# A change to a kernel

A Trainium2 kernel in raw Bass. Each change is traced through the code before it is run; then its result is given, and at the end why.

## The inputs

From the reference program:

~~~python
D_MODEL = 1024
BATCH = 1
SEQ = 512
DEPTH = 2
DEC_BATCH = 8
DEC_SEQ = 4
PAST_LEN = 4096
PAGE_SIZE = 128
N_EVEN = (DEPTH + 1) // 2
N_ODD = DEPTH // 2
RMS_EPS = 1e-6
NEG_INF = -1e30
FORCE_SCORE = 1e30
POOL_WIDTH = D_MODEL // 2
POOL_WINDOWS = (2, 4, 8, 16)
N_POOL_GROUPS = len(POOL_WINDOWS)
POOL_GROUP = POOL_WIDTH // N_POOL_GROUPS
POOL_STATE = max(POOL_WINDOWS) - 1
HEAD_DIM = 64
NSA_HEADS = (D_MODEL - POOL_WIDTH) // HEAD_DIM
NSA_KV_HEADS = 2
NSA_WIDTH = NSA_HEADS * HEAD_DIM
KV_COLS = NSA_KV_HEADS * HEAD_DIM
CMP_BLOCK = 32
CMP_STRIDE = 16
CMP_RATIO = CMP_BLOCK // CMP_STRIDE
SEL_BLOCK = 64
SEL_PER_STRIDE = SEL_BLOCK // CMP_STRIDE
SEL_TOPK = 16
WINDOW = 512
Q_BLOCK = 128
SEL_Q_CHUNK = 32
EVEN_IN = POOL_WIDTH + NSA_WIDTH + 6 * KV_COLS + 3 * NSA_HEADS
LRU_WIDTH = D_MODEL
LRU_BLOCKS = 4
LRU_BLOCK = LRU_WIDTH // LRU_BLOCKS
CONV_WIDTH = 4
LRU_C = 8.0
N_MEM = 256
XATTN_HEADS = 4
XATTN_HEAD_DIM = D_MODEL // XATTN_HEADS
~~~

The reference program's inputs, by name, type and shape:

~~~text
x_prompt: float32 [1, 512, 1024]
mem_prompt: float32 [1, 256, 1024]
x_sample: float32 [8, 4, 1024]
state_pool: float32 [1, 8, 15, 512]
cache_cmp_k: float32 [320, 1, 128, 2, 64]
cache_cmp_v: float32 [320, 1, 128, 2, 64]
cache_slc_k: float32 [320, 1, 128, 2, 64]
cache_slc_v: float32 [320, 1, 128, 2, 64]
cache_win_k: float32 [1, 8, 512, 2, 64]
cache_win_v: float32 [1, 8, 512, 2, 64]
state_lru_h: float32 [1, 8, 1024]
state_lru_conv: float32 [1, 8, 3, 1024]
cache_mem_k: float32 [2, 8, 256, 4, 256]
cache_mem_v: float32 [2, 8, 256, 4, 256]
page_table: int32 [8, 32]
norm_gain: float32 [2, 6, 1024]
mem_norm_gain: float32 [2, 1024]
w_in_even: float32 [1, 1024, 1816]
pool_w: float32 [1, 4, 128, 128]
pool_scale: float32 [1, 512]
w_cmp_k: float32 [1, 2, 64, 64]
w_cmp_v: float32 [1, 2, 64, 64]
w_out_even: float32 [1, 1024, 1024]
w_in_odd: float32 [1, 1024, 2048]
conv_w: float32 [1, 4, 1024]
conv_b: float32 [1, 1024]
lru_wa: float32 [1, 4, 256, 256]
lru_ba: float32 [1, 1024]
lru_wx: float32 [1, 4, 256, 256]
lru_bx: float32 [1, 1024]
lru_lambda: float32 [1, 1024]
w_out_odd: float32 [1, 1024, 1024]
w_xq: float32 [2, 1024, 1024]
w_xk: float32 [2, 1024, 1024]
w_xv: float32 [2, 1024, 1024]
w_xo: float32 [2, 1024, 1024]
w_ffn_gate: float32 [2, 1024, 2816]
w_ffn_up: float32 [2, 1024, 2816]
w_ffn_down: float32 [2, 2816, 1024]
~~~

## The kernel

This version passes the check below. Parts that the changes do not touch are left out, as marked.

~~~python
from contextlib import ExitStack
import numpy as np
import concourse.bass as bass
from concourse import mybir
F32 = mybir.dt.float32
F32R = mybir.dt.float32r
I32 = mybir.dt.int32
U32 = mybir.dt.uint32
ALU = mybir.AluOpType
ACT = mybir.ActivationFunctionType
AXX = mybir.AxisListType.X
P = 128
D = 1024
KC = D // P
TP = 512
NB, NT = 8, 4
TS = NB * NT
T = TP + TS
# ... lines 19 to 37 left out
NC = 4
# ... lines 39 to 41 left out
def _segments():
    at = 0
    for name, blocks, tiles in [
        ("w_in", NIN, 8), ("w_out0", 8, 8), ("mk0", 8, 8), ("mv0", 8, 8), ("xq0", 8, 8), ("xo0", 8, 8),
# ... lines 46 to 48 left out
    ]:
        WSEG[name] = (at, blocks, tiles)
        at += blocks
    return at
# ... lines 53 to 57 left out
INNER = {"w_out0": "mem0", "xq0": "xat0", "ffn0": "ffn_0", "w_in1a": "mix1",
# ... lines 59 to 68 left out
def _accumulators():
    n = 1
    ACC["s_mix0"] = 0
    for m in range(NIN):
# ... lines 73 to 75 left out
        elif m >= 2:
# ... lines 77 to 81 left out
    for i, (kind, k) in enumerate(FIRST):
        ACC[kind, k] = n + i
    n += len(FIRST)
    def place(name, k):
        nonlocal n
        ACC[name] = n
        n += k
        if name in INNER:
            ACC["s_" + INNER[name]] = ACC[name] + stats_at(name)
            n += 1
    for l in range(2):
        if l == 1:
            for name, k in (("w_in1a", 8), ("lru", 16), ("w_in1b", 8)):
                place(name, k)
        for name, k in [(f"w_out{l}", 8), (f"s_pmix{l}", 1), (f"mk{l}", 8), (f"mv{l}", 2), (f"xq{l}", 8), (f"xo{l}", 8),
                        (f"s_pxat{l}", 1), (f"ffn{l}", 2 * FC), (f"down{l}", 8), (f"s_pffn{l}", 1)]:
            place(name, k)
    return n
NACC = _accumulators()
def acc_of(name, i):
    return ACC[name] + i + (name in INNER and i >= stats_at(name))
PER = {"mv": 4, "down": DB}
def _consumer(b):
    for name, (b0, k, _) in WSEG.items():
        if b0 <= b < b0 + k:
            i = b - b0
            if name == "w_in":
                return ACC["in", i]
            if name == "lru":
                return ACC["lru"] + 4 * i + 3
            if name[:-1] in PER:
                return ACC[name] + i // PER[name[:-1]]
            return acc_of(name, i)
    raise ValueError(b)
PARTS = {b: n for n, b in enumerate(
    b for name, (b0, k, _) in WSEG.items() if name[:-1] in PER
    for b in range(b0, b0 + k) if (b - b0) % PER[name[:-1]] < PER[name[:-1]] - 1)}
SPLIT = [b for name, (b0, k, _) in WSEG.items() if name not in ("w_in", "lru") for b in range(b0, b0 + k)]
NSPLIT = {b: n for n, b in enumerate(SPLIT)}
TILES = [("cmp", b, kv, h) for b in range(NB) for kv in "kv" for h in range(2)]
for _hb in range(2):
    if not _hb:
        TILES += [("win", 0, "k", 0)]
    TILES += [("slc", 4 * _hb + j, "k", h) for h in range(2) for j in range(4)]
    TILES += [("win", _hb, "v", 0)]
    if not _hb:
        TILES += [("win", 1, "k", 0)]
    TILES += [("slc", 4 * _hb + j, "v", h) for h in range(2) for j in range(4)]
MEMK = [2 * q + e for e in range(2) for q in range(4)]
for _l in range(2):
    TILES += [(f"mem{_l}", b, "k", 0) for b in MEMK]
    TILES += [(f"mem{_l}", b, "v", 0) for b in range(NB)]
# ... lines 134 to 140 stand in the diff
BEFORE = []
def _places():
    last = {}
    turns = {}
    n0 = TILE["win", 0, "k", 0]
    for n, (kind, *_) in enumerate(TILES):
# ... lines 147 to 153 stand in the diff
        BEFORE.append(last.get(s))
        last[s] = n
_places()
CONST = {}
def _constants():
    parts = []
    at = 0
    def put(name, a):
        nonlocal at
        a = np.asarray(a, np.float32).reshape(P, -1)
        CONST[name] = (at, a.shape[1])
        parts.append(a)
        at += a.shape[1]
    p = np.arange(P)
    put("ident", np.eye(P))
    put("ones", np.ones((P, P)))
    put("causal", np.where(p[None, :] > p[:, None], NEG, 0.0))
    a = np.zeros((2, P, NSUB))
    for s in range(NSUB):
        for i in (s, s - 1):
            if 0 <= i < NSUB - 1:
                a[s // P, s % P, i] = 1.0 / 32.0
    put("pair", a.transpose(1, 0, 2))
    t = (np.arange(4)[None, :] * P + p[:, None])[:, :, None]
    i = np.arange(32)[None, None, :]
    put("cmpbias", np.where((i * 16 + 31 <= t) & (i < 31), 0.0, NEG))
    put("anyblock", (p >= 31).astype(np.float32))
    j, g, c, tt = p // 32, p // 16 % 2, p // 4 % 4, p % 4
    key = np.arange(TS)
    for hb in range(2):
        own = (key[None, :] // 4 == 4 * hb + j[:, None]) & (key[None, :] % 4 <= tt[:, None])
        put(f"newbias{hb}", np.where(own, 0.0, NEG))
        put(f"rep{hb}", np.pad((key[:, None] == (16 * hb + 4 * j + tt)[None, :]).astype(np.float32), ((0, 96), (0, 0))))
    put("oldbias", np.where(np.arange(4)[None, :] <= tt[:, None], NEG, 0.0))
    put("headmask", np.repeat(np.arange(8)[None, :] == (4 * g + c)[:, None], 3, axis=1))
    same = (j[:, None] == j[None, :]) & (g[:, None] == g[None, :]) & (tt[:, None] == tt[None, :])
    put("heads", same)
    fix = np.ones((4, 16))
    for k, w in enumerate(POOLW):
        fix[k, :w] = w / np.minimum(np.arange(w) + 1.0, w)
    put("poolfix", np.broadcast_to(fix.reshape(1, -1), (P, 64)))
    put("subrow", (p % 8))
    return np.concatenate(parts, axis=1)
CONSTANTS = _constants()
PARAM = {"gain": 0, "memgain": 96, "poolscale": 112, "convw": 116, "convb": 148, "ba": 156, "bx": 164, "lam": 172}
NPARAM = 180
def decoder_step(nc, a, w, o):
    with ExitStack() as ctx:
        def sb(name, shape, dt=F32):
            return ctx.enter_context(nc.sbuf_tensor(name, shape, dt))
        def sb_both(name, shape):
            at = -(-nc.sbuf_base // 32) * 32
            t = sb(name, shape)
            r = nc.alloc_sbuf_tensor_at(name + "_r", shape, F32R, offset=at)
            assert nc.sbuf_base == at + 4 * int(np.prod(shape[1:]))
            return t, r
        sems = {}
        def S(name):
            if name not in sems:
                sems[name] = ctx.enter_context(nc.semaphore(name))
            return sems[name]
# ... lines 215 to 218 left out
        mc, mc_r = sb_both("mc", [P, KC * T + NC * 2048])
# ... lines 220 to 222 left out
        whi_f, whi = sb_both("whi", [P, 2, KB * P])
        cring = mc[:, KC * T:KC * T + NC * 2048].rearrange("p (s n) -> p s n", s=NC)
# ... lines 225 to 240 left out
        def C(name):
            at, n = CONST[name]
            return cst[:, at:at + n]
# ... lines 244 to 313 left out
        mixr = mc_r[:, 0:KC * T].rearrange("p (c t) -> p c t", c=KC)
        yb = mc[:, KC * T:2 * KC * T].rearrange("p (c t) -> p c t", c=KC)
        cv = [mc[:, 2 * KC * T + q * CEX:2 * KC * T + (q + 1) * CEX] for q in range(2)]
        uprow = kstore[:, :, :].rearrange("p b n -> p (b n)")[:, 0:2 * T].rearrange("p (b t) -> p b t", b=2)
        th = [big[:, 16, :], big[:, 17, :], mc[:, 2 * KC * T:2 * KC * T + T], mc[:, 2 * KC * T + T:2 * KC * T + 2 * T]]
        lsp = spb[:, 0:8]
        lsn = spb[:, 8:16]
        ident = C("ident")
        accp = [ps[:, 2 * q:2 * q + 2, 0:H] for q in range(4)]
        ready = [S(f"acc_ready{q}") for q in range(4)]
        drained = [S(f"acc_drained{q}") for q in range(4)]
        wfull = [S(f"weights_full{s}") for s in range(NSLOT)]
        cfull = [S(f"cache_full{s}") for s in range(NC + XC + XW)]
        cplace = [cring[:, s, :] for s in range(NC)] + [
            big[:, Q:Q + 4, :].rearrange("p c t -> p (c t)")[:, 0:2048], flat[:, 1280:3328]]
        def acc_free(e, g, i=0):
            if g >= 4:
                e.wait_ge(drained[g % 4], i + g // 4)
        def acc_done(e, g, i=0):
            e.wait_ge(ready[g % 4], i + (g // 4 + 1))
        def acc_emptied(e, g, i=0):
            e.wait_ge(drained[g % 4], i + (g // 4 + 1))
        def weights_in(e, b, i=0):
            e.wait_ge(wfull[b % NSLOT], 16 * i + 16 * (b // NSLOT + 1))
        def block_used(e, b, i=0):
            if b in PARTS:
                e.wait_ge(S("part_used"), PARTS[b] + 1)
            else:
                acc_done(e, _consumer(b), i)
        def F(ap):
            return ap.bitcast(F32)
        def block_at(b, tiles):
            return (wring[:, b % NSLOT, 0:tiles * P], wring_r[:, b % NSLOT, 0:tiles * P],
                    whi[:, NSPLIT[b] % 2, 0:tiles * P])
        def tiles_of(b):
            for l in range(2):
                b0, k, _ = WSEG[f"down{l}"]
                if b0 <= b < b0 + k and (b - b0) % DB == DB - 1:
                    return FC - KB * (DB - 1)
            return KB
        def tile_in(e, *t):
            n = TILE[t]
            e.wait_ge(cfull[PLACE[n]], 16 * TURN[n])
            return place_of(n)
        def s_places(hb, hd, q):
            src = ps[:, 6 * hb + hd // 2, (hd % 2) * 256:(hd % 2) * 256 + 256].rearrange("p (d j r) -> p d j r", d=2, j=2)
            dst = mix[:, 2 * hd:2 * hd + 2, TP + 16 * hb:TP + 16 * hb + 16].rearrange("p d (j r) -> p d j r", j=2)
            return dst[:, :, :, 4 * q:4 * q + 4], src[:, :, :, 48 * q + 4 * hd:48 * q + 4 * hd + 4]
        def place_of(n):
            s = PLACE[n]
            if s == NC + XC and TILES[n][0] in ("win", "slc"):
# ... lines 365 to 370 stand in the diff
                return mc[:, (s - NC) * 2048:(s - NC) * 2048 + 2048]
            return cplace[s]
        def sample(ap):
            return ap.rearrange("p (b t) -> p b t", b=NB)
        block = ctx.enter_context(nc.Block())
        @block.sync
        def _(sp):
            for c in range(4):
                if c == 1:
                    sp.dma_start(x[:, :, TP:T], a["xs"]).then_inc(S("xs_loaded"), 16)
                sp.dma_start(x[:, 2 * c:2 * c + 2, 0:TP], a["xp"][:, 2 * c:2 * c + 2, :]).then_inc(S(f"x_loaded{c}"), 16)
            sp.dma_start(par[:, :], a["param"]).then_inc(S("const_loaded"), 16)
            sp.dma_start(cst[:, :], a["const"]).then_inc(S("const_loaded"), 16)
            sp.dma_start(poolw_sb, a["poolw"]).then_inc(S("small_loaded"), 16)
            sp.dma_start(wcmp_sb, a["wcmp"]).then_inc(S("small_loaded"), 16)
            sp.dma_start(lh0[:, :, :], a["lruh"]).then_inc(S("small_loaded"), 16)
            def load(name):
                b0, k, tiles = WSEG[name]
                dst = [wring[:, s, :] for s in range(NSLOT)]
                looped = k == 2 * FC
                for i in range(8 if looped else k):
                    b = b0 + i
                    if b >= NSLOT:
                        block_used(sp, b - NSLOT)
                    n = tiles_of(b) * P
# ... lines 396 to 406 stand in the diff
                        sp.dma_start(cext[:, :, 3 + TP:CEX], a["lruconv"]).then_inc(S("conv_past"), 16)
                if looped:
                    with sp.Fori(0, k // 4 - 2) as i:
                        for j in range(4):
                            acc_done(sp, _consumer(b0 + 4 + j), i)
                            s = (b0 + j) % NSLOT
                            sp.dma_start(dst[s], w[name][4 * i + (8 + j)]).then_inc(wfull[s], 16)
            for name in WSEG:
                load(name)
            for name, n in (("out_pool", 1), ("out_kv", 6), ("win_copied", 3), ("out_mem", 4), ("out_conv", 2),
                            ("out_y", 8), ("out_lru", 1)):
                sp.wait_ge(S(name), 16 * n)
        @block.gpsimd
        def _(pool):
            pool.dma_start(idx[:, :], a["pages"]).then_inc(S("pages_loaded"), 16)
            pool.memset(epsc[:, :], EPS).then_inc(S("pool_set"), 1)
            pool.memset(ext, 0.0).then_inc(S("pool_set"), 1)
            pool.memset(qbd, 0.0).then_inc(S("pool_set"), 1)
            pool.wait_ge(S("pool_set"), 2)
            pool.dma_start(ext[:, :, 16 + TP:EXT], a["poolpast"]).then_inc(S("pool_past"), 16)
            def tile_used(n):
                kind, b, kv, hh = TILES[n]
                if kind == "cmp":
                    pool.wait_ge(S("cmp_used"), n + 1)
                elif kind == "win":
                    pool.wait_ge(S("sw_sc" if kv == "k" else "sw_pv"), b + 1)
                elif kind == "slc" and kv == "k":
                    pool.wait_ge(S("kt_tr"), 32 * (b // 4) + 4 * (4 * hh + 3) + b % 4 + 1)
                elif kind == "slc":
                    pool.wait_ge(S("sv_used"), 8 * (b // 4) + 4 * hh + b % 4 + 1)
                else:
                    at_ = MEMK.index(b) if kv == "k" else b
                    pool.wait_ge(S("mk_used" if kv == "k" else "mv_used"), 8 * int(kind[3]) + at_ + 1)
            def tile(n):
                kind, b, kv, hh = TILES[n]
                s = PLACE[n]
                if BEFORE[n] is not None:
                    tile_used(BEFORE[n])
                elif NC <= s < NC + XC:
# ... lines 446 to 451 stand in the diff
                if kind == "cmp" or kind == "slc":
                    pool.indirect_dma_start(dst, None, a[kind + kv], bass.IndirectOffsetOnAxis(
                        ap=idx[:, 2 * b + hh:2 * b + hh + 1].bitcast(U32), axis=0)).then_inc(cfull[s], 16)
                elif kind == "win":
                    pool.dma_start(dst, a["win" + kv][b]).then_inc(cfull[s], 16)
                else:
                    pool.dma_start(dst, a["mem" + kv][int(kind[3]), b]).then_inc(cfull[s], 16)
            def sums(name, upto=7):
                n = NORM[name]
                wd = NMEM if name.startswith("mem") else T
                for c in range(1, upto):
                    pool.wait_ge(S("sq_ready"), SQ0[name] + c + 1)
                    if c == 1 and n:
                        pool.wait_ge(S("rms_ready"), RMS0[name])
                    if c > 1:
                        pool.wait_ge(S("sq_summed"), 6 * n + c - 1)
                    pool.tensor_tensor(ssum[:, 0:wd], sq[:, 0, 0:wd] if c == 1 else ssum[:, 0:wd], sq[:, c % 2, 0:wd],
                                       ALU.add).then_inc(S("sq_summed"), 1)
            pool.wait_ge(S("idx_ready"), 1)
            for n in range(NC):
                tile(n)
            k = 0
            at = NC
            for g in range(4):
                pool.wait_ge(S("ext_ready"), g + 1)
                if g:
                    pool.wait_ge(S("pool_d"), g)
                src, lo = ext[:, g, :], 0
                for lev in range(g + 1):
                    dst = bufs[lev % 2]
                    sh = 1 << lev
                    if lev:
                        pool.wait_ge(S("win_step"), k)
                    lo += sh
                    pool.tensor_tensor(dst[:, lo:EXT], src[:, lo:EXT], src[:, lo - sh:EXT - sh],
                                       ALU.add).then_inc(S("win_step"), 1)
                    k += 1
                    src = dst
                pool.wait_ge(S("win_step"), k)
                pool.tensor_tensor(src[:, 16:32], src[:, 16:32], C("poolfix")[:, 16 * g:16 * g + 16],
                                   ALU.mult).then_inc(S("win_step"), 1)
                k += 1
                for _ in range(6):
                    tile(at)
# ... lines 496 to 504 stand in the diff
                if l:
                    for m in range(4, 8):
                        acc_emptied(pool, acc_of("w_in1a", m))
                    pool.tensor_copy(convp, cext[:, :, TP:TP + 3]).then_inc(S("pool_set"), 1)
                    pool.tensor_copy(convs, cext[:, :, 3 + TP:CEX].rearrange("p c (b t) -> p c b t", b=NB)[:, :, :, 4:7]
                                     ).then_inc(S("pool_set"), 1)
                    for m in range(8):
                        acc_emptied(pool, ACC["lru"] + 2 * m + 1)
                        pool.tensor_tensor(big[:, 8 + m, :], big[:, 8 + m, :], mix[:, m, :], ALU.mult).then_inc(S("gated"), 1)
                    pool.wait_ge(S("lmix_ready"), 8)
                n0 = TILE[f"mem{l}", 0, "k", 0]
                for n in range(n0, n0 + NC):
                    tile(n)
                sums(f"mem{l}")
                sums(f"pmix{l}")
                sums(f"xat{l}")
                acc_done(pool, ACC[f"mv{l}"] + 1)
                pool.memset(xqd, 0.0).then_inc(S("xq_zero"), 1)
                for n in range(n0 + NC, n0 + 16):
                    tile(n)
                sums(f"pxat{l}")
                sums(f"pffn{l}")
        @block.scalar
        def _(act):
            def square(name, c, src):
                n = NORM[name]
                wd = NMEM if name.startswith("mem") else T
                if c >= 2:
                    act.wait_ge(S("sq_summed"), 6 * n + (c - 1 if name in BY_CHUNK else max(c - 2, 1)))
                elif c == 0 and n:
                    act.wait_ge(S("sq_summed"), 6 * n)
                dst = sq[:, c % 2, 0:wd]
                if len(src.shape) == 3:
                    dst = halves(dst)
                act.activation(dst, src, ACT.Square).then_inc(S("sq_ready"), 1)
            def root(name):
                g = ACC["s_" + name]
                acc_done(act, g)
                if NORM[name]:
                    act.wait_ge(S("rinv_ready"), RMS0[name])
                if name.startswith("mem"):
                    src, dst = ps[:, 2 * (g % 4), 0:NMEM], rms[:, 0:NMEM]
                else:
                    src, dst = accp[g % 4], halves(rms[:, :])
                act.activation(dst, src, ACT.Sqrt, bias=epsc[:, 0:1], scale=1.0 / D).then_inc(S("rms_ready"), 1)
                act.wait_ge(S("rms_ready"), RMS0[name] + 1)
                act.sem_inc(drained[g % 4], 1)
            def root_half(name, a_):
                g = ACC["s_" + name]
                if a_:
                    acc_done(act, g)
                else:
# ... lines 557 to 658 left out
            for kind, k in FIRST:
                g = ACC[kind, k]
                pa, pb = 2 * (g % 4), 2 * (g % 4) + 1
                if kind == "in":
# ... lines 663 to 670 left out
                elif kind == "mean":
                    evict(g, meant, ps[:, pa:pa + 2, 0:NSUB])
                elif kind == "cmp":
# ... lines 674 to 682 left out
                if (kind, k) == ("cmp", 6):
                    prompt_inputs()
                elif (kind, k) == ("pool", 0):
# ... lines 686 to 702 left out
                for g in range(2):
                    act.wait_ge(S("pa_tr"), 2 * u + g + 1)
                    if u >= 2:
                        act.wait_ge(S("pa_pv"), u - 1)
                    act.activation(ppt[:, u % 2, g, 0:n], ps[:, 4 + g, 0:n], ACT.Copy).then_inc(S("pa_trc"), 1)
            def p_out(c):
                act.wait_ge(S("pa_pv"), 8 * c + 8)
                act.activation(mix[:, 4 + c, 0:TP], ps[:, 6 + c % 2, :], ACT.Copy).then_inc(S("pa_out"), 1)
            act.wait_ge(S("sp_abs"), 1)
            act.activation(spb[:, 16:24], spb[:, 24:32], ACT.Exp, scale=-1.0).then_inc(S("sp_exp"), 1)
            for u in range(34):
                if u < 32:
                    p_exp(u)
                if 1 <= u <= 32:
                    p_evac(u - 1)
                if u >= 2 and (u - 2) % 8 == 7:
                    p_out((u - 2) // 8)
            def soft(sbuf, k):
                act.wait_ge(S("sm_max"), k + 1)
                act.activation(sbuf, sbuf, ACT.Exp, bias=sst[:, k, 1:2], scale=SC,
                               accum_out=sst[:, k, 2:3]).then_inc(S("sm_exp"), 1)
            def soft_first(hb):
                soft(pce[:, 1:256], 3 * hb)
                act.wait_ge(S("sw_sc"), hb + 1)
                act.activation(swin[:, 0:512], ps[:, 2, :], ACT.Copy).then_inc(S("sw_cp"), 1)
            soft_first(0)
            for hb in range(2):
                for k in range(8):
                    for j in range(3):
                        act.wait_ge(S("kt_tr"), 32 * hb + 4 * k + j + 1)
                        if k >= 2:
                            act.wait_ge(S("kt_sc"), 8 * hb + k - 1)
                        act.activation(ktb[:, k % 2, j, :], ps[:, j, :], ACT.Copy).then_inc(S("kt_trc_a"), 1)
                    if k == 1:
                        soft(swin, 3 * hb + 1)
                act.wait_ge(S("sc_tr"), hb + 1)
                act.activation(pst2, ps[:, 2, 0:256], ACT.Copy).then_inc(S("sc_trc"), 1)
                act.wait_ge(S("sw_tr"), hb + 1)
                act.activation(pwn[0:TS, :], ps[0:TS, 2, 256:384], ACT.Copy).then_inc(S("sw_trc"), 1)
                act.activation(pwt, ps[:, 3, :], ACT.Copy).then_inc(S("sw_trc"), 1)
                def s_exp(k):
                    piece = sslc[:, 512 * k:min(512 * k + 512, PAST + TS)]
                    act.activation(piece, piece, ACT.Exp, bias=sst[:, 3 * hb + 2, 1:2], scale=SC,
                                   accum_out=sxs[:, k:k + 1]).then_inc(S("sx_exp"), 1)
                act.wait_ge(S("sm_max"), 3 * hb + 3)
                for k in range(9):
                    s_exp(k)
                    if 2 <= k and k % 2 == 0:
                        act.wait_ge(S("sp_tr"), 8 * hb + k - 1)
                        act.activation(spt[:, (k - 2) * 512:(k - 1) * 512], ps[:, 0, :], ACT.Copy).then_inc(S("sp_trc_a"), 1)
                act.wait_ge(S("spn_tr"), hb + 1)
# ... lines 754 to 760 stand in the diff
            for g in range(2):
                rows = slice(64 * g, 64 * g + 64)
                for c in range(4):
                    act.activation(
                        sample(mix[rows, 4 + c, TP:T]),
                        ps[rows, 7, 0:256].rearrange("p (b g c t) -> p b g c t", g=2, c=4, t=4)[:, :, g, c, :],
                        ACT.Copy).then_inc(S("so_out"), 1)
            act.wait_ge(S("so_out"), 8)
            mix_hi()
            def cross(l):
                def x_exp(qt):
                    n = 4 * l + qt
                    act.wait_ge(S("xp_max"), n + 1)
                    if n:
                        act.wait_ge(S("xp_tr"), 2 * n)
                    for hd in range(4):
                        act.activation(xpp[:, hd, :], ps[:, 2 + hd // 2, (hd % 2) * 256:(hd % 2) * 256 + 256],
                                       ACT.Exp, bias=xpm[:, 4 + hd:5 + hd], scale=SX,
                                       accum_out=xpm[:, 8 + hd:9 + hd]).then_inc(S("xp_exp"), 1)
                def x_evac(qt):
                    n = 4 * l + qt
                    for k in range(2):
                        act.wait_ge(S("xp_tr"), 2 * n + k + 1)
                        act.activation(xpt[:, 4 * k:4 * k + 4, qt * P:qt * P + P],
                                       ps[:, 4 + k, :].rearrange("p (i t) -> p i t", i=4), ACT.Copy).then_inc(S("xp_trc"), 1)
                def s_copy(hb):
                    act.wait_ge(S("mv_used"), 8 * l + 4 * (hb + 1))
                    act.activation(xvr[:, hb, 0:512], ps[:, 6 * hb, :], ACT.Copy).then_inc(S("xv_copied_a"), 1)
                def s_out(hb):
                    act.wait_ge(S("xv_tr"), 2 * l + hb + 1)
                    for hd in (0, 1):
                        for q in range(2):
                            dst, src = s_places(hb, hd, q)
                            act.activation(dst, src, ACT.Copy).then_inc(S("xv_out_a"), 1)
                x_exp(0)
                x_evac(0)
                x_exp(1)
                act.wait_ge(S("xs_max"), l + 1)
                act.activation(xsp, ps[:, 1, 0:256], ACT.Exp, bias=xsm[:, 1:2], scale=SX,
                               accum_out=xsm[:, 2:3]).then_inc(S("xs_exp"), 1)
                act.wait_ge(S("xs_tr"), l + 1)
                act.activation(xst, ps[:, 0, 256:512], ACT.Copy).then_inc(S("xs_trc"), 1)
                x_evac(1)
                x_exp(2)
                s_copy(0)
                x_evac(2)
                x_exp(3)
                s_out(0)
                s_copy(1)
                x_evac(3)
                s_out(1)
                act.wait_ge(S("xv_out_a"), 8 * (l + 1))
# ... lines 813 to 818 left out
            def layer_end(l):
                act.wait_ge(S("mem_loaded"), 16 * (l + 1))
                for c in range(8):
                    square(f"mem{l}", c, memn[:, c, :])
# ... lines 823 to 911 left out
                    w_next("w_in1b", m)
                if m == 7:
                    acc_done(act, ACC["w_in1b"] + 7)
                    mix_hi(range(4), "lmix_ready")
                acc_emptied(act, ACC["w_in1b"] + m)
                act.activation(yb[:, m, :], yb[:, m, :], ACT.Gelu_apprx_tanh).then_inc(S("gelu_ready"), 1)
            mix_hi(range(4, 8), "lmix_ready")
            act.wait_ge(S("lru_done"), 2)
            act.dma_start(o["lru_h"], lh[:, :, :]).then_inc(S("out_lru"), 16)
            layer_end(1)
            for c in range(0, 8, 2):
                act.wait_ge(S("x_ready"), 40 + c + 2)
                act.dma_start(o["yp"][:, c:c + 2, :], x[:, c:c + 2, 0:TP]).then_inc(S("out_y"), 16)
                act.dma_start(o["ys"][:, c:c + 2, :], x[:, c:c + 2, TP:T]).then_inc(S("out_y"), 16)
        @block.vector
        def _(dve):
            steps = [0]
            def link(ins):
                steps[0] += 1
                ins.then_inc(S("dve_step"), 1)
                dve.wait_ge(S("dve_step"), steps[0])
            def sums(name, first=4):
                for c in range(first, 7):
                    dve.wait_ge(S("sq_ready"), SQ0[name] + c + 1)
                    if c > 1:
                        dve.wait_ge(S("sq_summed"), 6 * NORM[name] + c - 1)
                    dve.tensor_tensor(ssum[:, :], sq[:, 0, :] if c == 1 else ssum[:, :], sq[:, c % 2, :],
                                      ALU.add).then_inc(S("sq_summed"), 1)
            sums("mix0", 1)
            dve.wait_ge(S("const_loaded"), 32)
            dve.wait_ge(S("pages_loaded"), 16)
            dve.tensor_scalar(idx[:, :], idx[:, :], 8.0, C("subrow"), ALU.mult, ALU.add).then_inc(S("idx_ready"), 1)
            def inverse(name):
                wd = NMEM if name.startswith("mem") else T
                if name in HALVED:
                    for a_ in range(2):
                        dve.wait_ge(S("rms_ready"), RMS0[name] + a_ + 1)
                        dve.reciprocal(halves(rinv[:, :])[:, a_, :], halves(rms[:, :])[:, a_, :]).then_inc(S("rinv_ready"), 1)
                    dve.wait_ge(S("rinv_ready"), RMS0[name] + 2)
                    return
                dve.wait_ge(S("rms_ready"), RMS0[name] + 1)
                dve.reciprocal(rinv[:, 0:wd], rms[:, 0:wd]).then_inc(S("rinv_ready"), 1)
                dve.wait_ge(S("rinv_ready"), RMS0[name] + 1)
            def norm_apply(name, gain):
                inverse(name)
                for c in range(8):
                    dve.scalar_tensor_tensor(out=h[:, c, :], in0=x[:, c, :], scalar=G("gain", 8 * gain + c),
                                             in1=rinv[:, :], op0=ALU.mult, op1=ALU.mult).then_inc(S("h_ready"), 1)
            def scale(r, c):
                dve.tensor_tensor(y[:, c, :], y[:, c, :], rinv[:, :], ALU.mult).then_inc(S("y_scaled"), 1)
            def add(r, c):
                dve.wait_ge(S("y_scaled"), 8 * r + c + 1)
# ... lines 964 to 969 stand in the diff
                    scale(r, c)
                    if c:
                        add(r, c - 1)
                add(r, 7)
            def residual(name, r, source, tail=None):
                inverse(name)
                dve.wait_ge(S("y_ready"), Y_DONE[r])
                scale(r, 0)
                add(r, 0)
                for c in range(1, 7):
                    scale(r, c)
                    if c > 1:
                        add(r, c - 1)
                g = acc_of(source, 7)
                acc_done(dve, g)
                dve.scalar_tensor_tensor(out=halves(y[:, 7, :]), in0=accp[g % 4], scalar=G("gain", 8 * GAIN_Y[r] + 7),
                                         in1=halves(rinv[:, :]), op0=ALU.mult, op1=ALU.mult).then_inc(S("y_scaled"), 1)
                add(r, 6)
                add(r, 7)
                dve.sem_inc(drained[g % 4], 1)
                if r < 5:
                    for c in range(8):
                        x_lo(r, c)
                        if c == 5:
                            w_lo(tail)
            def w_lo(b, i=0):
                dve.wait_ge(S("w_hi"), 4 * i + (NSPLIT[b] + 1))
                src, lo, hi = block_at(b, tiles_of(b))
                dve.tensor_tensor(lo, src, F(hi), ALU.subtract).then_inc(S("w_lo"), 1)
            def w_next(name, m, i=0):
                w_lo(WSEG[name][0] + m + 2, i)
            def x_lo(r, c):
                dve.wait_ge(S("xg_ready"), 8 * r + c + 1)
                dve.scalar_tensor_tensor(out=yr[:, c, :], in0=x[:, c, :], scalar=G("gain", 16 * (r + 1) + c), in1=F(hr[:, c, :]),
                                         op0=ALU.mult, op1=ALU.subtract).then_inc(S("x_lo"), 1)
            def mix_lo(r, chunks=range(8)):
                for c in chunks:
                    dve.wait_ge(S("mix_hi"), 8 * r + c + 1)
                    dve.tensor_tensor(mixr[:, c, :], mix[:, c, :], F(hr[:, c, :]), ALU.subtract).then_inc(S("mix_lo"), 1)
            norm_apply("mix0", 0)
            lam = par[:, PARAM["lam"]:PARAM["lam"] + 8]
            link(dve.tensor_scalar(spb[:, 32:40], lam, -1.0, None, ALU.mult))
            dve.tensor_tensor(spb[:, 24:32], lam, spb[:, 32:40], ALU.max).then_inc(S("sp_abs"), 1)
            dve.wait_ge(S("pool_set"), 2)
            dve.wait_ge(S("pool_past"), 16)
            wsteps = 0
            def small_inputs():
                acc_emptied(dve, ACC["in", VCM])
                dve.wait_ge(S("pool_set"), 3)
                for g in range(2):
                    rows = slice(64 * g, 64 * g + 64)
                    for c in range(4):
# ... lines 1022 to 1099 left out
            def p_max(u):
# ... lines 1101 to 1103 left out
                dve.wait_ge(S("pa_sc"), u + 1)
# ... lines 1105 to 1176 left out
            for hb in range(2):
                for k in range(9):
                    if k:
                        at, n = 512 * (k - 1), 8 * hb + k
# ... lines 1181 to 1183 left out
                        dve.tensor_tensor(
                            sslc[:, at:at + 512].rearrange("p (r b s) -> p r b s", r=4, s=4),
# ... lines 1186 to 1193 left out
                    if k:
                        dve.wait_ge(S("sl_ev"), n)
                        dve.tensor_reduce(smx[:, k - 1:k], sslc[:, at:at + 512], AXX, ALU.max)
# ... lines 1197 to 1214 left out
            def layer_end(l):
# ... lines 1216 to 1222 left out
                inverse(f"mem{l}")
# ... lines 1224 to 1298 left out
                def hidden(gs, m, hid, lo, hh, n0, i=0):
                    for j in range(2):
# ... lines 1301 to 1309 left out
                        dve.wait_ge(S("silu_ready"), 2 * i + (n0 + j + 1))
# ... lines 1311 to 1313 left out
                        dve.wait_ge(S("hid_hi"), 2 * i + (n0 + j + 1))
# ... lines 1315 to 1409 left out
        def _(pe):
# ... lines 1411 to 1413 left out
            def stats(name):
                g = ACC["s_" + name]
                acc_free(pe, g)
                wd = NMEM if name.startswith("mem") else H
                pe.wait_ge(S("sq_summed"), 6 * (NORM[name] + 1))
                banks = range(1 if name.startswith("mem") else 2)
# ... lines 1420 to 1434 left out
            def chunk(g, b, hi, lo, n_i=0, tiles=KB, k0=0, kn=KB, arrives=None):
# ... lines 1436 to 1438 left out
                for k in range(tiles):
                    if arrives:
                        pe.wait_ge(S(arrives[0]), arrives[1] + k0 + k + 1)
                    at = slice(k * P, k * P + P)
                    first, end = k0 + k == 0, k0 + k == kn - 1
                    for wt, src, p_ in ((wh, hi, 0), (wh, lo, 1), (wl, hi, 2)):
                        for a_ in range(2):
                            last = mm(accp[g % 4][:, a_, :], wt[:, at], src[:, k0 + k, a_ * H:a_ * H + H],
                                      first and p_ == 0, end and p_ == 2, skip_group_check=True)
                return last
            def last_halves(g, b, hi, lo, tiles, k0, kn, norm):
# ... lines 1450 to 1452 left out
                def half(a_, ks):
                    for k in ks:
                        at = slice(k * P, k * P + P)
                        for wt, src, p_ in ((wh, hi, 0), (wh, lo, 1), (wl, hi, 2)):
                            last = mm(accp[g % 4][:, a_, :], wt[:, at], src[:, k0 + k, a_ * H:a_ * H + H],
# ... lines 1458 to 1474 left out
            def chunk_stats(norm, c):
# ... lines 1476 to 1483 left out
                elif c == 7:
# ... lines 1485 to 1545 left out
            def prompt_inputs():
                for kind, k in FIRST[FIRST.index(("cmp", 6)) - 3:FIRST.index(("cmp", 6)) + 1]:
                    acc_emptied(pe, ACC[kind, k])
# ... lines 1549 to 1563 left out
                for u in range(32):
                    c, g, qt = u // 8, u // 4 % 2, u % 4
                    rows = slice(64 * g, 64 * g + 64)
                    at = (4 * c + qt) * 32
                    last = mm(ps[:, 6 + g, at:at + 32], big[rows, Q + c, qt * P:qt * P + P],
# ... lines 1569 to 1577 left out
            for kind, k in FIRST:
                g = ACC[kind, k]
                pa, pb = 2 * (g % 4), 2 * (g % 4) + 1
                acc_free(pe, g)
                if kind == "in":
                    last = plain(g, WSEG["w_in"][0] + k, h, 8, 0, KC, None if k else "h_ready")
                elif kind == "mean":
# ... lines 1585 to 1590 left out
                elif kind == "cmp":
# ... lines 1592 to 1602 left out
                if (kind, k) == ("cmp", 6):
                    prompt_inputs()
            for kind, k in FIRST[-4:]:
                acc_emptied(pe, ACC[kind, k])
# ... lines 1607 to 1612 left out
            def p_scores(u):
# ... lines 1614 to 1621 left out
                last.then_inc(S("pa_sc"), 1)
# ... lines 1623 to 1660 left out
            def to_rows(b, probs, values, stop=False, selected=False):
                bank, at = (6, 256) if selected else (7, 256 + P * (b // 4))
                ins = mm(ps[32 * (b % 4):32 * (b % 4) + 32, bank, at:at + P], probs, values, (b, selected) not in opened, stop,
# ... lines 1664 to 1666 left out
            def s_first(hb):
# ... lines 1668 to 1676 left out
                wk = tile_in(pe, "win", hb, "k", 0)
# ... lines 1678 to 1690 left out
            def k_turn(hb, k):
                for j in range(4):
                    if k % 4 == 0:
                        tile_in(pe, "slc", 4 * hb + j, "k", k // 4)
                    kt_ = place_of(TILE["slc", 4 * hb + j, "k", k // 4])
# ... lines 1696 to 1700 left out
                    elif j == 2:
                        pe.wait_ge(S("sw_cp"), hb + 1)
                    elif j == 3 and hb:
                        pe.wait_ge(S("spn_trc"), 1)
                    for r in range(4):
                        at = (4 * (k % 4) + r) * P
                        last = pe.transpose(ps[:, j, r * P:r * P + P], kt_[:, at:at + P], ident)
                    last.then_inc(S("kt_tr"), 1)
            def k_scores(hb, k):
# ... lines 1710 to 1713 left out
                elif k == 1:
# ... lines 1715 to 1723 left out
            for hb in range(2):
# ... lines 1725 to 1747 left out
                wv = tile_in(pe, "win", hb, "v", 0)
# ... lines 1749 to 1755 left out
                last.then_inc(S("sw_pv"), 1)
                for k in range(8):
# ... lines 1758 to 1760 left out
                    for r in range(4):
                        at = (4 * k + r) * P
                        last = pe.transpose(ps[:, k % 2, r * P:r * P + P], sslc[:, at:at + P], ident)
# ... lines 1764 to 1768 left out
                for hh in range(2):
                    pe.wait_ge(S("sp_trc_a"), 4 * hb + 2 * (hh + 1))
                    pe.wait_ge(S("sp_trc_v"), 4 * hb + 2 * (hh + 1))
                    vts = [tile_in(pe, "slc", 4 * hb + j, "v", hh) for j in range(4)]
                    for r in range(16):
                        for j in range(4):
                            at = (16 * hh + r) * P + 32 * j
                            last = to_rows(4 * hb + j, spt[:, at:at + 32], vts[j][:, r * P:r * P + P], selected=True)
                            if r == 15:
                                last.then_inc(S("sv_used"), 1)
# ... lines 1779 to 1785 left out
            def cross(l):
# ... lines 1787 to 1817 left out
                def s_values(hb):
                    mvs = [tile_in(pe, f"mem{l}", 4 * hb + j, "v", 0) for j in range(4)]
                    for f in range(2):
                        for kt in range(2):
                            for j in range(4):
                                at = kt * P + 32 * ((4 * hb + j) // 2)
                                last = mm(ps[32 * j:32 * j + 32, 6 * hb + f, :], xst[:, at:at + 32],
# ... lines 1825 to 1834 left out
                def s_scores(e):
                    mks = [tile_in(pe, f"mem{l}", 2 * q + e, "k", 0) for q in range(4)]
# ... lines 1837 to 1865 left out
            def layer_end(l):
# ... lines 1867 to 1881 left out
                for m in range(8):
# ... lines 1883 to 1887 left out
                    for k in (2 * (m % 4), 2 * (m % 4) + 1):
                        at = slice((k % 2) * 512, (k % 2) * 512 + 512)
                        for kt in range(2):
                            for wt, src, p_ in ((wh, memhi, 0), (wl, memhi, 1), (wh, memlo, 2)):
                                last = mm(ps[:, 2 * (g % 4) + kt, :], src[:, k, kt * P:kt * P + P], wt[:, at],
# ... lines 1893 to 1926 left out
def kernel(**inputs):
# ... lines 1928 to 1931 left out
    arr["xp"] = _chunks(v["x_prompt"][0])
    arr["xs"] = _chunks(v["x_sample"].reshape(TS, D))
    arr["mem"] = _chunks(v["mem_prompt"][0])
    past = v["state_pool"][0].transpose(2, 0, 1)
    past = np.pad(past, ((0, 0), (0, 0), (0, 4))).reshape(4, P, NB * 19)
    arr["poolold"] = np.ascontiguousarray(v["state_pool"][0, :, NT:]).reshape(P, -1)
# ... lines 1938 to 1942 left out
    arr["winold_k"] = np.ascontiguousarray(wk[:, 4:]).reshape(P, -1)
    arr["winold_v"] = np.ascontiguousarray(wv[:, 4:]).reshape(P, -1)
# ... lines 1945 to 1972 left out
    wts = {"w_in": _blocks(wi, 8), "w_out0": _blocks(wo, 8), "w_in1a": _blocks(v["w_in_odd"][0][:, :D], 8),
# ... lines 1974 to 1986 left out
    outs = {
        "yp": [P, KC, TP], "ys": [P, KC, TS], "pool": [P, 4, 15 + TS], "poolold": [P, NB * 11 * 4], "kv": [6, P, T],
        "wink_s": [P, NB * 508], "winv_s": [P, NB * 508], "memk": [2, P, 8, NMEM], "memv": [2, P, 8, 256],
# ... lines 1990 to 1993 left out
    a = {n: nc.dram_tensor(f"in_{n}", t.shape, mybir.dt.from_np(t.dtype), kind="ExternalInput").ap() for n, t in arr.items()}
    w = {n: nc.dram_tensor(f"w_{n}", t.shape, F32, kind="ExternalInput").ap() for n, t in wts.items()}
    o = {n: nc.dram_tensor(f"out_{n}", s, F32, kind="ExternalOutput").ap() for n, s in outs.items()}
# ... lines 1997 to 2006 left out
    past_rows = r["poolold"].reshape(1, NB, 11, 512)
# ... lines 2008 to 2011 left out
    win = []
    for i, n in ((4, "wink_s"), (5, "winv_s")):
        win.append(kv[i][:TP].reshape(1, 1, TP, 2, 64))
        old = r[n].reshape(1, NB, 508, 2, 64)
        win.append(np.concatenate([old, kv[i][TP:].reshape(1, NB, NT, 2, 64)], axis=2))
# ... lines 2017 to 2021 left out
    return (yp, ys, pool_p, pool_s, kvp[0], kvs[0], kvp[1], kvs[1], kvp[2], kvs[2], kvp[3], kvs[3],
            win[0], win[1], win[2], win[3], lh[:1].reshape(1, 1, D), lh[1:].reshape(1, NB, D), conv_p, conv_s, mk, mv)
~~~

## The check

Each version is built for the chip and then run in the instruction-level simulator with its race detector on. The run must end, and the outputs must be finite and agree with the reference within bounds. A version can fail by a data race, a semaphore race, a deadlock, NaN or inf, wrong values, a read of memory that it has not written, or a refusal by the build. The simulator fills memory that was never written with NaN and refuses most reads of bytes that still belong to an earlier tile. The race detector takes semaphore waits and drains, with what follows from them, as order. Queue order serves between TensorE's matmuls and transposes, except in the row-tile case below; on another engine it does not order a compute instruction's write after an earlier compute instruction's read, whatever the distance. It also counts as data races, when nothing orders them, two engines on one PSUM bank and 32-partition quadrant, reads included; two matmuls from different row tiles of one tiling mode into one bank and quadrant; and two Pool instructions in which different Q7 cores both read or both write the same 16 partitions, the cores being counted from each operand's start partition. A wait on an engine's compute instruction covers its earlier compute instructions. Most reads of SBUF or PSUM bytes last written under another tensor's name are refused, padding included.

## Change 1, to the kernel above

~~~diff
--- before.py
+++ after.py
@@ -134,7 +134,7 @@
 TILE = {t: i for i, t in enumerate(TILES)}
 XC = 2
 XW = 4
-SLC_PLACES = [0, 1, 2, 3, 6, 7, 4, 5]
+SLC_PLACES = [0, 1, 2, 3, 7, 8, 9, 6, 4, 5]
 MEM_PLACES = [0, 1, 2, 3, 4, 5, 6, 7, 8, 9, 0, 1, 2, 3, 6, 7]
 PLACE = []
 TURN = []
@@ -147,7 +147,7 @@
         if kind == "cmp":
             s = n % NC
         else:
-            s = MEM_PLACES[n - TILE[kind, 0, "k", 0]] if kind.startswith("mem") else SLC_PLACES[(n - n0) % 8]
+            s = MEM_PLACES[n - TILE[kind, 0, "k", 0]] if kind.startswith("mem") else SLC_PLACES[(n - n0) % 10]
         PLACE.append(s)
         turns[s] = turns.get(s, 0) + 1
         TURN.append(turns[s])
@@ -365,6 +365,9 @@
                 return whi_f[:, :, :].rearrange("p a n -> p (a n)")
             if s == NC + XC + 1 and TILES[n][0] in ("win", "slc"):
                 return sums4[:, 0:2048]
+            if s >= NC + XC + 2 and TILES[n][0] in ("win", "slc"):
+                at = (s - NC - XC - 2) * 2048
+                return x[:, :, :].rearrange("p c t -> p (c t)")[:, at:at + 2048]
             if s >= NC + XC:
                 return swork[:, (s - NC - XC) * 2048:(s - NC - XC) * 2048 + 2048]
             if s >= NC and TILES[n][0].startswith("mem"):
@@ -396,11 +399,18 @@
                     sp.dma_start(dst[b % NSLOT][:, 0:n], w[name][i][:, 0:n]).then_inc(wfull[b % NSLOT], 16)
                     if (name, i) in (("w_out0", 3), ("w_out1", 0)):
                         if name == "w_out0":
+                            sp.wait_ge(S("pa_sc"), 5)
+                            sp.dma_start(o["wink_s"], a["winold_k"]).then_inc(S("win_copied"), 16)
+                            sp.dma_start(o["winv_s"], a["winold_v"]).then_inc(S("win_copied"), 16)
+                            sp.dma_start(o["poolold"], a["poolold"]).then_inc(S("win_copied"), 16)
                             sp.wait_ge(S("so_done"), 2)
                         else:
                             sp.wait_ge(S("xf_ready"), 8)
                             sp.wait_ge(S("pool_set"), 5)
                         sp.dma_start(memn, a["mem"]).then_inc(S("mem_loaded"), 16)
+                        if name == "w_out0":
+                            sp.dma_start(x[:, :, 0:TP], a["xp"]).then_inc(S("x_back"), 16)
+                            sp.dma_start(x[:, :, TP:T], a["xs"]).then_inc(S("x_back"), 16)
                     if i == 3 and name == "w_in1a":
                         acc_done(sp, ACC["down0"] + 7)
                         sp.wait_ge(S("conv_zero"), 1)
@@ -446,6 +456,8 @@
                     pool.wait_ge(S("pa_pv"), 32)
                 elif s == NC + XC + 1:
                     pool.wait_ge(S("sub_ready"), 32)
+                elif s >= NC + XC + 2:
+                    pool.wait_ge(S("h_ready"), 8)
                 if s >= NC + XC and kind not in ("win", "slc"):
                     acc_done(pool, acc_of(f"xq{kind[3]}", 7))
                 dst = place_of(n)
@@ -496,9 +508,6 @@
                     at += 1
             for n in range(at, TILE["win", 0, "k", 0]):
                 tile(n)
-            pool.dma_start(o["wink_s"], a["winold_k"]).then_inc(S("win_copied"), 16)
-            pool.dma_start(o["winv_s"], a["winold_v"]).then_inc(S("win_copied"), 16)
-            pool.dma_start(o["poolold"], a["poolold"]).then_inc(S("win_copied"), 16)
             for n in range(TILE["win", 0, "k", 0], TILE["mem0", 0, "k", 0]):
                 tile(n)
             for l in range(2):
@@ -754,7 +763,7 @@
                 act.activation(spn[0:TS, :], ps[0:TS, 3, 0:P], ACT.Copy).then_inc(S("spn_trc"), 1)
                 if not hb:
                     soft_first(1)
-            act.wait_ge(S("sv_used"), 9)
+            act.wait_ge(S("sw_pv"), 2)
             for m in range(2):
                 w_hi(WSEG["w_out0"][0] + m)
             act.wait_ge(S("so_done"), 2)
@@ -964,6 +973,8 @@
                 dve.tensor_tensor(x[:, c, :], x[:, c, :], y[:, c, :], ALU.add).then_inc(S("x_ready"), 1)
             def residual_between(name, r, between):
                 inverse(name)
+                if r == 0:
+                    dve.wait_ge(S("x_back"), 32)
                 dve.wait_ge(S("y_ready"), Y_DONE[r])
                 for c in range(8):
                     w_next(between, c)
~~~

### Trace

Step 1. Hunks in order.
- `SLC_PLACES` grows from 8 to 10 entries: 0,1,2,3,7,8,9,6,4,5.
- The modulus in `_places` becomes 10. `PLACE`, `TURN` and `BEFORE` change among the win and slc tiles.
- `place_of` sends win/slc tiles in places 8 and 9 into `x`, at flat columns 0 and 2048.
- SP: the three `win_copied` DMAs arrive after a wait `pa_sc` 5. Two DMAs reload `x` after `so_done` 2, on a new semaphore `x_back`.
- Pool: the first use of places 8 and 9 waits `h_ready` 8.
- Pool: the three `win_copied` DMAs go.
- ACT: `sv_used` 9 becomes `sw_pv` 2 before `w_hi`.
- DVE: `residual_between` waits `x_back` 32 when `r == 0`.

Step 2. Tile numbering, relative to `n0`. 0 is win0k; 1-4 are slc k h0 and 5-8 slc k h1 of half 0; 9 is win0v; 10 is win1k; 11-14 are v h0 and 15-18 v h1; 19-22 and 23-26 are the k tiles of half 1; 27 is win1v; 28-31 and 32-35 are its v tiles.
With modulus 10: place 8 holds 5, 15, 25, 35; place 9 holds 6, 16, 26; place 6 holds 7, 17, 27; place 7 holds 4, 14, 24, 34; place 4 holds 8, 18, 28; place 5 holds 9, 19, 29. Place 0 holds 0, 10, 20, 30.
`cfull` has NC + XC + XW = 10 entries, so indices 8 and 9 exist.

Step 3. Bounds in `x`. It is [P, 8, 544], or 4352 floats per partition. Slices 0:2048 and 2048:4096 fit. The order of tests in `place_of` sends 6 to `whi_f` and 7 to `sums4` before the new `s >= NC + XC + 2`; mem tiles miss the new branch and still reach `swork`. The indirect DMA destination is a plain two-dimensional slice, and the tile is written and read through the same name `x`.

Step 4. Can the Pool queue deadlock? Its waits on `BEFORE`, run by hand:
- Tiles 0-3 follow cmp tiles, on `cmp_used`.
- Tile 4 (place 7) waits `sub_ready` 32; 5 and 6 wait `h_ready` 8; 7 has no wait; 8 and 9 (places 4 and 5) wait `pa_pv` 32. These belong to work that needs no win or slc tile.
- Tile 10 waits `sw_sc` 1. Tiles 11-14 wait `kt_tr` 13 to 16, and 15-18 wait 29 to 32, all from half 0's `k_turn`, whose tiles 1-8 are already issued.
- Tile 19 follows 9: `sw_pv` 1. Tile 20 follows 10: `sw_sc` 2.

Step 5. Is `sw_sc` 2 reachable before tile 20 lands? It comes from `s_first(1)`, which takes win1k, tile 10, long issued. Half 0's values need tiles 11-18, also issued. ACT runs `soft_first(1)` after half 0 and before half 1's `ktb` copies, which fits PE scoring win1k before turning half 1's keys. PE's exact position for the call is left out, but the ACT order agrees with it.
Tiles 21-28 follow 11-18: `sv_used` 1 to 8, all half 0. Tiles 29-32 follow 19-22: `kt_tr` 45 to 48. Tiles 33-35 follow 23-25: 61 to 63. Half 1's key turns need only 19-26, issued before. Its win1v is 27, also before 29. No tile waits for a consumer that needs a later tile, so the cycle does not form.

Step 6. First overwrite of `x`. Earlier readers are the squares on ACT and `norm_apply` on DVE, whose `h[:, c, :]` write increments `h_ready`. The eighth increment covers DVE's earlier reads; the squares feed the sums, the root and `rinv` before `h`. The initial loads lie before those squares. The Pool wait `h_ready` 8 therefore orders the tile writes after every visible early access. Turns 2 and later in places 8 and 9 wait `kt_tr` 29, 30, then `sv_used` 5, 6, then `kt_tr` 63, which are PE increments after the reads.

Step 7. Restore of `x`. SP waits `so_done` 2, then reloads `x[:, :, 0:TP]` from `a["xp"]` and the sample columns from `a["xs"]`. Are the last reads of places 8 and 9 finished? Tile 35 is read in the half-1 selected values; tiles 25 and 26 are read in `k_turn(1, 4..7)`. `so_done` 2 is where ACT reads the finished outputs in bank 7, so it follows half 1's PE work; its increment is left out. PE waits `cfull` for each tile, so Pool's DMA writes are ordered before the reload too.
Both reloads count on one semaphore, and the only reader waits the full 32; the DMA page of the Trainium skill says only the complete count means that all data landed, and 32 leaves no partial sum.

Step 8. Next reader of `x`. The `add` of residual 0 reads and writes it; ACT's gain products and the squares follow `x_ready`. The new wait is in `residual_between` only. Is r 0 handled there? The call is left out, but that function interleaves `w_next(between, c)` over eight chunks, suited to the eight-block `mk` segment which follows `w_out`, while `residual` fuses the last chunk of a source. Its guard `r == 0` would otherwise be dead code. If so, the wait stands before the first `add(r, 0)`.
Could DVE hang on it? SP reaches the reload after issuing w_out0 block 3, and `so_done` does not depend on a later SP load.

Step 9. `whi`. The tile in place 6 is last 27, win1v, read before `sw_pv` 2. The ACT wait `sw_pv` 2 precedes both `w_hi` writes, so the old `sv_used` 9 is correctly replaced: no slc v tile of half 1 lies in place 6 now. First use, tile 7, has no predecessor; `whi` serves only `SPLIT` blocks, starting at w_out0, so nothing earlier touches it.

Step 10. `sums4`, place 7. Its last tile moves from 29 to 34, live until `sv_used` 15. Does anything reuse those bytes earlier? The definition is left out. The visible ACT writes between are `w_hi` into `whi`, then `mix` outputs after `so_done`. No printed line touches it. Places 4 and 5 now end at 28 and 29 instead of 30 and 31, which only shortens them.

Step 11. Mem tiles. Places 0-3 follow 30-33; places 4 and 5 follow 28 and 29; 6 to 9 follow 27, 34, 35 and 26. Each waits its PE count, and places 6 to 9 still run `acc_done(... xq ...)` before writing `swork`, because that test is separate from the `if` chain. `TURN` counts every use, so `tile_in` asks for the right multiple.

Step 12. The moved copies. They are DRAM to DRAM, float32 on both sides, so legal from SP; the final wait is still `win_copied` 48. `pa_sc` 5 comes from the prompt scores, which need only `FIRST` inputs and loads already issued. The removed Pool lines carried no wait.

Step 13. No printed line yields a race, a cycle or a stale read. The riskiest new access is the borrowing of `x`: `h_ready` 8 closes its start, and `so_done` 2 with `x_back` 32 closes its end. What remains open is the unseen reuse of `sums4` and the unseen call for r 0. The forecast is a pass.

Verdict before the run: it passes the check (chance of passing: 86 in 100).

### Result

The version passed the check. It also gave the right result on a Trainium2 chip.

## Why change 1 passed

A near version failed with a data race:

~~~text
RaceCondition: Single-core race (core 0)
WRITE(whi_r_53) without proper synchronization with prior op READ(whi) which is PE instruction #1464, but this WRITE is only synchronized with PE instructions through #1458.
Prior Instruction I-7701 :  PE Matmult out=[dt.float32@ps_set+265472:[[4096, 32], [1, 128]]] in=[dt.float32@whi_set:[[2048, 128], [1, 128]], dt.float32@work_set+6464:[[8704, 128], [1, 32]]] start_tensor_calc=False stop_tensor_calc=False tile_size=(128, 32) tile_position=(0, 64) 
[cut]
~~~

From that version to this one:

~~~diff
--- before.py
+++ after.py
@@ -135,5 +135,5 @@
 XC = 2
 XW = 4
-SLC_PLACES = [0, 1, 2, 3, 6, 7, 8, 9, 4, 5]
+SLC_PLACES = [0, 1, 2, 3, 7, 8, 9, 6, 4, 5]
 MEM_PLACES = [0, 1, 2, 3, 4, 5, 6, 7, 8, 9, 0, 1, 2, 3, 6, 7]
 PLACE = []
@@ -764,5 +764,5 @@
                 if not hb:
                     soft_first(1)
-            act.wait_ge(S("sv_used"), 9)
+            act.wait_ge(S("sw_pv"), 2)
             for m in range(2):
                 w_hi(WSEG["w_out0"][0] + m)
~~~

The place most easily broken is place 6, which `place_of` puts in `whi_f`, the buffer that `w_hi` rewrites for the first w_out0 blocks. The new list has 6 at index 7, so it holds tiles 7, 17 and 27. Tile 27 is the last window value tile, released by `sw_pv` 2, which is exactly what ACT now awaits before `w_hi`.

The near version had 6 at index 4, so its tiles were 4, 14, 24 and 34. Tile 34 is the third value tile of the second `hh` turn of half 1, and its reads end at `sv_used` 15. ACT waited only for `sv_used` 9, the end of tile 28. The message fits: a PE read of `whi` at `tile_position=(0, 64)`, which is j = 2, unordered with a write of `whi_r`. In the eight-place kernel place 6 ended at tile 28, so `sv_used` 9 sufficed there.

The placement is the cure. `sv_used` 9 follows `sw_pv` 2 in PE order, so the new wait is the earlier one and is enough only because of the new order. The rule, from the message, is that a write must be synchronised with the last read; the tile arithmetic is from the code.

The borrowed `x` is closed by `h_ready` 8, `so_done` 2 and `x_back` 32.

The trace in hindsight. The forecast was right, and step 9 decided it: "The tile in place 6 is last 27, win1v, read before `sw_pv` 2." The recounted values agree: 36 tiles, `kt_tr` 45 to 48 and 61 to 63, `sv_used` 15 for tile 34.

Steps 7 and 8 rested on the unseen increment of `so_done` and the unseen call with `r == 0`, and step 10 on the unseen definition of `sums4`. The pass settles these for the checker, and the correct chip result agrees. The trace ranked `x` as the riskiest access; the near failure was in `whi`, which step 9 had closed correctly.

To carry over. When the rotation of tiles over borrowed buffers changes length or order, recompute the last tile in each place and compare its release count with the wait of the buffer's next owner.
